# A change to a kernel

A Trainium2 kernel in Tile. Each change is traced through the code before it is run; then its result is given, and at the end why.

## The inputs

From the reference program:

~~~python
D_MODEL = 1024
BATCH = 1
SEQ = 512
DEPTH = 2
GRID_W = 64
CTX_LEN = 256
EPS = 1e-6
FOURIER_HEADS = 4
FOURIER_HEAD_DIM = D_MODEL // 8
FOURIER_WIDTH = FOURIER_HEADS * FOURIER_HEAD_DIM
HEAD_DIM = 64
N_Q_HEADS = (D_MODEL // 2) // HEAD_DIM
N_KV_HEADS = 2
GQA_GROUP = N_Q_HEADS // N_KV_HEADS
ATTN_WIDTH = N_Q_HEADS * HEAD_DIM
KV_WIDTH = N_KV_HEADS * HEAD_DIM
Q_END = FOURIER_WIDTH + ATTN_WIDTH
IN_WIDTH = Q_END + 2 * KV_WIDTH
MIX_WIDTH = FOURIER_WIDTH + ATTN_WIDTH
WINDOW = 128
BLOCK = 128
ROPE_THETA = 10000.0
POOL_WINDOWS = (2, 4, 8, 16)
POOL_GROUP = D_MODEL // len(POOL_WINDOWS)
FFN_HIDDEN = ((-(-8 * D_MODEL // 3)) + 255) // 256 * 256
N_EVEN = (DEPTH + 1) // 2
N_ODD = DEPTH // 2
kernel_name = "hybrid_fourier_window_pool_dit"
_drawn_inputs = setup_inputs
def setup_inputs(seed: int = 0) -> dict:
    key = jax.random.key(seed)
    ks = jax.random.split(key, 18)
    f32 = jnp.float32
    def nrm(k, shape, s=1.0):
        return s * jax.random.normal(k, shape, f32)
    return {
        'x': nrm(ks[0], (BATCH, SEQ, D_MODEL)),
        'c': nrm(ks[1], (BATCH, D_MODEL)),
        'ctx': nrm(ks[2], (BATCH, CTX_LEN, D_MODEL)),
        'c_ctx': nrm(ks[3], (D_MODEL,)),
        'ada_w': nrm(ks[4], (DEPTH, D_MODEL, 6 * D_MODEL), 0.5 * D_MODEL ** -0.5),
        'ada_b': nrm(ks[5], (DEPTH, 6 * D_MODEL), 0.02),
        'norm_mix_g': 1.0 + nrm(ks[6], (DEPTH, D_MODEL), 0.05),
        'norm_ffn_g': 1.0 + nrm(ks[7], (DEPTH, D_MODEL), 0.05),
        'mix_in_w': nrm(ks[8], (N_EVEN, D_MODEL, IN_WIDTH), D_MODEL ** -0.5),
        'mix_out_w': nrm(ks[9], (N_EVEN, MIX_WIDTH, D_MODEL), MIX_WIDTH ** -0.5),
        'attn_sink': nrm(ks[10], (N_EVEN, N_Q_HEADS), 0.5),
        'pool_w': nrm(ks[11], (N_ODD, len(POOL_WINDOWS), POOL_GROUP, POOL_GROUP), POOL_GROUP ** -0.5),
        'pool_scale': 1.0 + nrm(ks[12], (N_ODD, D_MODEL), 0.1),
        'ffn_w1': nrm(ks[13], (DEPTH, D_MODEL, FFN_HIDDEN), D_MODEL ** -0.5),
        'ffn_w3': nrm(ks[14], (DEPTH, D_MODEL, FFN_HIDDEN), D_MODEL ** -0.5),
        'ffn_w2': nrm(ks[15], (DEPTH, FFN_HIDDEN, D_MODEL), FFN_HIDDEN ** -0.5),
        'final_g': 1.0 + nrm(ks[16], (D_MODEL,), 0.05),
    }
def setup_inputs(seed=0):
    import zlib
    import numpy as np
    out = dict(_drawn_inputs(seed))
    spreads = {}
    factors = {'ctx': 3.798, 'norm_mix_g': 3.625, 'norm_ffn_g': 2.669, 'attn_sink': 8.0}
    for name, (base, spread) in spreads.items():
        noise = np.random.default_rng([zlib.crc32(name.encode()), seed]).standard_normal(out[name].shape)
        drawn = base * np.exp(spread * noise) if base else spread * noise
        out[name] = __import__('jax').numpy.asarray(drawn.astype(out[name].dtype))
    for name, factor in factors.items():
        out[name] = (out[name] * factor).astype(out[name].dtype)
    return out
~~~

## The kernel

This version passes the check below.

~~~python
from contextlib import ExitStack
import concourse.bass as bass
import concourse.tile as tile
from concourse import mybir
from concourse.masks import make_identity
from concourse._compat import with_exitstack
F32 = mybir.dt.float32
F32R = mybir.dt.float32r
BF16 = mybir.dt.bfloat16
AF = mybir.ActivationFunctionType
ALU = mybir.AluOpType
AX = mybir.AxisListType
PSUM = bass.MemoryType.PSUM
P = 128
T = 512
L = 256
KT = 8
D = 1024
NHID = 22
GROUPS = [(0, 8), (8, 8), (16, 6)]
EPS = 1e-6
WINS = (2, 4, 8, 16)
NEG = -1e38
TC_ARGS = {}
@with_exitstack
def kernel_body(
    ctx: ExitStack,
    tc: tile.TileContext,
    xT: bass.AP,
    cond: bass.AP,
    condR: bass.AP,
    ctxT: bass.AP,
    adaP: bass.AP,
    adaR: bass.AP,
    adaB: bass.AP,
    gains: bass.AP,
    sink: bass.AP,
    wa: bass.AP,
    wf: bass.AP,
    wo: bass.AP,
    wp: bass.AP,
    w1: bass.AP,
    w3: bass.AP,
    w2a: bass.AP,
    w2b: bass.AP,
    rope: bass.AP,
    dft: bass.AP,
    band: bass.AP,
    outT: bass.AP,
):
    nc = tc.nc
    cp = ctx.enter_context(tc.tile_pool(name="cp", bufs=1))
    wp_ = ctx.enter_context(tc.tile_pool(name="wp", bufs=3))
    mm = ctx.enter_context(tc.tile_pool(name="mm", bufs=3, space=PSUM))
    fl = ctx.enter_context(tc.tile_pool(name="fl", bufs=1, space=PSUM))
    ss = ctx.enter_context(tc.tile_pool(name="ss", bufs=2, space=PSUM))
    def act(out, in_, func=AF.Copy, **kw):
        return nc.scalar.activation(out=out, in_=in_, func=func, **kw)
    def f32(ap):
        return ap.bitcast(F32)
    cond_sb = cp.tile([P, KT, 2], F32, name="cond_sb")
    nc.sync.dma_start(out=cond_sb, in_=cond)
    h = cp.tile([P, KT, T], F32, name="h")
    for i in range(4):
        nc.sync.dma_start(out=h[:, 2 * i:2 * i + 2, :], in_=xT[:, 2 * i:2 * i + 2, :])
    adaB_sb = cp.tile([P, 2, 48], F32, name="adaB_sb")
    nc.sync.dma_start(out=adaB_sb, in_=adaB)
    g_sb = cp.tile([P, 6, KT], F32, name="g_sb")
    nc.sync.dma_start(out=g_sb, in_=gains)
    sink_sb = cp.tile([P, 8], F32, name="sink_sb")
    nc.sync.dma_start(out=sink_sb, in_=sink)
    ones = cp.tile([P, P], F32, name="ones")
    nc.vector.memset(ones, 1.0)
    eps = cp.tile([P, 1], F32, name="eps")
    nc.vector.memset(eps, EPS)
    ident = cp.tile([P, P], F32, name="ident")
    make_identity(nc, ident)
    identb = cp.tile([P, P], BF16, name="identb")
    nc.vector.tensor_copy(identb, ident)
    mask_f = wp_.tile([P, 2, P], F32, tag="whi", bufs=3, name="mask_f")
    nc.vector.memset(mask_f, 0.0)
    nc.gpsimd.affine_select(out=mask_f[:, 0, :], in_=mask_f[:, 0, :], pattern=[[1, P]],
                            compare_op=ALU.is_ge, fill=NEG, base=0, channel_multiplier=-1)
    nc.gpsimd.affine_select(out=mask_f[:, 1, :], in_=mask_f[:, 1, :], pattern=[[-1, P]],
                            compare_op=ALU.is_ge, fill=NEG, base=0, channel_multiplier=1)
    mask = cp.tile([P, 2, P], BF16, name="mask")
    nc.vector.tensor_copy(mask, mask_f)
    nsink = cp.tile([P, 8], F32, name="nsink")
    nc.vector.tensor_scalar_mul(nsink, sink_sb, -1.0)
    condB = cp.tile([P, D], F32, name="condB")
    nc.sync.dma_start(out=condB, in_=condR)
    act(condB, condB, AF.Silu)
    def raw_tile(n, name):
        return wp_.tile([P, n], F32, tag="raw", bufs=4, name=name)
    alt = {"pool": None, "n": 0}
    def load_split(src, n, name):
        raw = raw_tile(n, name + "_r")
        nc.sync.dma_start(out=raw, in_=src)
        pool, t = wp_, ""
        if alt["pool"] is not None:
            alt["n"] += 1
            if alt["n"] % 2 == 0:
                pool, t = alt["pool"], "2"
        hi = pool.tile([P, n], F32R, tag="whi" + t, bufs=3, name=name + "_h")
        act(hi, raw)
        lo = pool.tile([P, n], F32R, tag="wlo" + t, bufs=3, name=name + "_l")
        nc.vector.tensor_tensor(lo, raw, f32(hi), op=ALU.subtract)
        return hi, lo
    def passes(acc, w, m, start, stop):
        (wh, wl), (mh, ml) = w, m
        nc.tensor.matmul(acc, wh, mh, start=start, stop=False)
        nc.tensor.matmul(acc, wl, mh, start=False, stop=False)
        nc.tensor.matmul(acc, wh, ml, start=False, stop=stop)
    def ada_load(src, alloc):
        units = []
        for u in range(4):
            units.append(alloc())
            nc.sync.dma_start(out=units[-1], in_=src[:, 2 * u:2 * u + 2, :].rearrange("p k c -> p (k c)"))
        return units
    def ada_cols(rows, ps, ps2, nt, ncond):
        act(rows, ps)
        for t in range(nt):
            nc.tensor.transpose(ps2[:, t * P:(t + 1) * P], rows[:, t * P:(t + 1) * P], ident)
        red = cp.tile([P, nt, ncond], F32, tag=f"adared{nt}", bufs=2, name="red")
        v = ps2.rearrange("p (t g c) -> p t c g", t=nt, g=4, c=32)[:, :, 0:ncond, :]
        nc.vector.tensor_reduce(out=red, in_=v, op=ALU.add, axis=AX.X)
        return red
    ada = [cp.tile([P, 48], F32, name=f"ada{l}") for l in range(2)]
    def ada_cols_v(l, t0, n=8):
        for t in range(t0, t0 + n):
            r = raw_tile(1024, "ada_r")
            nc.sync.dma_start(out=r, in_=adaR[48 * l + t])
            nc.vector.scalar_tensor_tensor(out=r, in0=r, scalar=1.0, in1=condB, op0=ALU.mult, op1=ALU.mult,
                                           accum_out=ada[l][:, t:t + 1])
            if t == t0 + n - 1:
                nc.vector.tensor_tensor(ada[l][:, t0:t0 + n], ada[l][:, t0:t0 + n], adaB_sb[:, l, t0:t0 + n],
                                        op=ALU.add)
            yield
    def norm_rstd(pool, src, n, evac=False, banks=None, warm_at=1,
                  sq=("tmp", 8, "tmp", 8)):
        acc = None
        for kt in range(KT):
            s = pool.tile([P, n], F32, tag=sq[0], bufs=sq[1], name="sq") if kt else \
                pool.tile([P, n], F32, tag=sq[2], bufs=sq[3], name="sqa")
            if warm_at == KT - 1 and kt in (1, 4):
                nc.gpsimd.tensor_tensor(s, src[kt], src[kt], op=ALU.mult)
            else:
                act(s, src[kt], AF.Square)
            if kt == warm_at:
                warm = cp.tile([P, 1], F32, tag="warm", bufs=2, name="warm")
                act(warm, s[:, 0:1], AF.Sqrt)
            if acc is None:
                acc = s
            elif kt < KT - 1:
                nc.vector.tensor_tensor(acc, acc, s, op=ALU.add)
        nb = n // P
        R = 32 * nb
        ps = banks[0] if banks else mm.tile([P, 512], F32, tag="mm", name="nrm_ps")
        for m, src_ in enumerate((acc, s)):
            for b in range(nb):
                nc.tensor.matmul(ps[32 * b:32 * b + 32, 0:P], ones[:, 0:32], src_[:, b * P:(b + 1) * P],
                                 start=(m == 0), stop=(m == 1), tile_position=(0, 32 * b))
        std = cp.tile([P, P], F32, tag="std", bufs=2, name="std")
        act(std[:R], ps[:R, 0:P], AF.Sqrt, scale=1.0 / D, bias=eps[:R])
        rs = cp.tile([P, P], F32, tag="std", bufs=2, name="rs")
        nc.vector.reciprocal(out=rs[:R], in_=std[:R])
        bc = banks[1] if banks else mm.tile([P, 512], F32, tag="mm", name="bc_ps")
        for b in range(nb):
            nc.tensor.matmul(bc[:, b * P:(b + 1) * P], ident[:R, 32 * b:32 * b + 1].broadcast_to([R, P]), rs[:R],
                             start=True, stop=True)
        if not evac:
            return bc[:, :n]
        rstd = pool.tile([P, n], F32, tag="Uh" if n == T else "Ul", bufs=1, name="rstd")
        act(rstd, bc[:, :n])
        return rstd
    def norm_apply(pool, src, n, rstd, A, B, hi, lo):
        u = pool.tile([P, n], F32, tag="tmp", bufs=8, name="nrm_u")
        nc.vector.scalar_tensor_tensor(out=u, in0=src, scalar=A, in1=rstd, op0=ALU.mult, op1=ALU.mult)
        act(hi, u, AF.Identity, bias=B)
        nc.vector.scalar_tensor_tensor(out=lo, in0=u, scalar=B, in1=f32(hi), op0=ALU.add, op1=ALU.subtract)
    def scale_cols(l, t0, gi, name):
        a = cp.tile([P, KT], F32, name=name)
        nc.vector.scalar_tensor_tensor(out=a, in0=ada[l][:, t0:t0 + KT], scalar=1.0, in1=g_sb[:, gi, :],
                                       op0=ALU.add, op1=ALU.mult)
        return a
    with ExitStack() as es:
        pa = es.enter_context(tc.tile_pool(name="pa", bufs=1))
        pt = es.enter_context(tc.tile_pool(name="pt", bufs=2))
        def sl(name, n=512, dt=F32, tag="tmp", bufs=8):
            return pt.tile([P, n], dt, tag=tag, bufs=bufs, name=name)
        condS = sl("condS", n=256, tag="gr", bufs=1).rearrange("p (k c) -> p k c", k=KT)
        nc.vector.memset(condS, 0.0)
        act(condS[:, :, 0:2], cond_sb, AF.Silu)
        hv = [h[:, k, :] for k in range(KT)]
        rstd_x = norm_rstd(pt, hv, T, evac=True, warm_at=KT - 1)
        xn = []
        s1 = ss.tile([P, 1024], F32, tag="s", name="s_kv")
        s2 = ss.tile([P, 1024], F32, tag="s", name="s_cx")
        ctx_sb = [sl("ctx_sb", tag="ft", bufs=4) for _ in range(4)]
        ctx_v = [ctx_sb[k // 2][:, (k % 2) * L:(k % 2 + 1) * L] for k in range(KT)]
        XH = [sl("XH", n=4 * T, dt=F32R, tag="b8", bufs=4).rearrange("p (k t) -> p k t", k=4) for _ in range(2)]
        XL = [sl("XL", n=4 * T, dt=F32R, tag="b8", bufs=4).rearrange("p (k t) -> p k t", k=4) for _ in range(2)]
        perm_sb = pa.tile([P, P], F32, name="perm_sb")
        Ct = sl("Ct", tag="f", bufs=4)
        St = sl("St", tag="f", bufs=4)
        misc = s2[:, 512:1024]
        mcols, nu = [], [0]
        def unit():
            nu[0] += 1
            return raw_tile(512, "ada_q") if nu[0] % 3 == 0 else sl("ada_q", tag="q", bufs=8)
        adau = []
        def ada_rows(units, ps, n):
            for u, r in enumerate(units):
                for k in range(2):
                    kt = 2 * u + k
                    g = kt % 4
                    nc.tensor.matmul(ps[32 * g:32 * g + 32, :], condS[:, kt, :], r[:, k * n:(k + 1) * n],
                                     start=(kt < 4), stop=(kt >= 4), tile_position=(0, 32 * g))
        def modulation(kt):
            ps, ps2 = misc[:, 0:256], misc[:, 256:512]
            ada_rows(adau[kt], ps, 256)
            red = ada_cols(sl("rows", n=256), ps, ps2, 2, 2)
            m = cp.tile([P, 2, 2], F32, name=f"mcol{kt}")
            b = adaB_sb[:, 0, kt:kt + 9:8]
            nc.vector.tensor_tensor(m, red, b.unsqueeze(2).broadcast_to([P, 2, 2]), op=ALU.add)
            a = cp.tile([P, 2], F32, name=f"acol{kt}")
            nc.vector.tensor_scalar(a, m[:, 1, :], 1.0, g_sb[:, 0, kt:kt + 1], op0=ALU.add, op1=ALU.mult)
            mcols.append((a, m))
        wkv = []
        war = []
        def load_kt(kt):
            raw = sl("wa_r", n=774, tag="d3", bufs=8)[:, 0:768]
            adau.append(ada_load(adaP[kt], unit))
            nc.sync.dma_start(out=raw, in_=wa[kt])
            war.append(raw)
        def project_x(kt):
            raw = war[kt]
            a, m = mcols[kt]
            xh, xl = XH[kt // 4][:, kt % 4, :], XL[kt // 4][:, kt % 4, :]
            norm_apply(pt, h[:, kt, :], T, rstd_x, a[:, 0:1], m[:, 0, 0:1], xh, xl)
            xn.append((xh, xl))
            wh = wp_.tile([P, 512], F32R, tag="whi", bufs=3, name="wa_h")
            act(wh, raw[:, 0:512])
            wl = wp_.tile([P, 512], F32R, tag="wlo", bufs=3, name="wa_l")
            nc.vector.tensor_tensor(wl, raw[:, 0:512], f32(wh), op=ALU.subtract)
            if kt % 2 == 0:
                wkv.append([sl("wkv", n=640, dt=F32R, tag="p", bufs=10) for _ in range(2)])
            kh, kl = [t[:, (kt % 2) * 256:(kt % 2) * 256 + 256] for t in wkv[-1]]
            act(kh, raw[:, 512:768])
            nc.vector.tensor_tensor(kl, raw[:, 512:768], f32(kh), op=ALU.subtract)
            accs = [s1[:, 0:512], s1[:, 512:1024]] + qps
            for j in range(6):
                if j < 2:
                    w = (kh[:, j * P:(j + 1) * P], kl[:, j * P:(j + 1) * P])
                else:
                    w = (wh[:, (j - 2) * P:(j - 1) * P], wl[:, (j - 2) * P:(j - 1) * P])
                passes(accs[j], w, (xh, xl), kt == 0, kt == KT - 1)
        def project_ctx(kt):
            a, m = mcols[kt]
            ch, cl = sl("cnh", n=L, dt=F32R, tag="g", bufs=2), sl("cnl", n=L, dt=F32R, tag="f", bufs=4)
            norm_apply(pt, ctx_v[kt], L, rstd_c, a[:, 1:2], m[:, 0, 1:2], ch, cl)
            for j in range(2):
                c0 = (kt % 2) * 256 + j * P
                w = [t[:, c0:c0 + P] for t in wkv[kt // 2]]
                passes(s2[:, j * L:(j + 1) * L], w, (ch, cl), kt == 0 and j == 0, kt == KT - 1 and j == 1)
        for kt in range(3):
            load_kt(kt)
        modulation(0)
        qps = [mm.tile([P, 512], F32, tag="mm", name=f"q_ps{j}") for j in range(3)]
        qps.append(fl.tile([P, 512], F32, tag="fl", name="q_ps3"))
        modulation(1)
        for kt in range(KT):
            if kt + 3 < KT:
                load_kt(kt + 3)
            if kt + 2 < KT:
                modulation(kt + 2)
            project_x(kt)
            if kt == 3:
                for i in range(4):
                    nc.sync.dma_start(out=ctx_sb[i], in_=ctxT[:, 2 * i:2 * i + 2, :].rearrange("p k t -> p (k t)"))
                nc.sync.dma_start(out=perm_sb, in_=rope[:, 0:P])
                nc.sync.dma_start(out=Ct, in_=rope[:, P:P + 512])
                nc.sync.dma_start(out=St, in_=rope[:, P + 512:P + 1024])
            if kt == 5:
                rstd_c = norm_rstd(pt, ctx_v, L, evac=True, banks=(misc[:, 0:128], misc[:, 256:512]),
                                   sq=("g", 2, "f", 4))
            if kt == 6:
                for k in range(5):
                    project_ctx(k)
        for k in range(5, KT):
            project_ctx(k)
        r0s = []
        for src_ in [s1[:, 0:512]] + qps:
            r0 = sl("r_0", n=640, tag="p", bufs=10)
            act(r0[:, 0:512], src_)
            r0s.append(r0[:, 0:512])
        vt = [sl("vt"), sl("vt", n=L)]
        act(vt[0], s1[:, 512:1024])
        KH = [sl(f"KH{i}", n=774, dt=F32R, tag="d3", bufs=8) for i in range(2)]
        KL = [sl(f"KL{i}", n=774, dt=F32R, tag="d3", bufs=8) for i in range(2)]
        QS = [sl(f"QS{i}", dt=F32R, tag="q", bufs=8) for i in range(8)]
        VS = pa.tile([P, 6, 2, 64], F32, name="VS")
        def rot(r0, sw):
            nc.tensor.matmul(sw, perm_sb, r0, start=True, stop=True)
            t1 = sl("r_t1")
            nc.vector.tensor_tensor(t1, r0, Ct, op=ALU.mult)
            t2 = sl("r_t2")
            nc.vector.tensor_tensor(t2, sw, St, op=ALU.mult)
            r = sl("r_r")
            nc.vector.tensor_tensor(r, t1, t2, op=ALU.add)
            return r
        def split_k(src, c0, n):
            for kv in range(2):
                a, b = slice(64 * kv, 64 * kv + 64), slice(64 - 64 * kv, 128 - 64 * kv)
                act(KH[kv][a, c0:c0 + n], src[a, :])
                act(KH[kv][b, c0:c0 + n], src[a, :])
                nc.vector.tensor_tensor(KL[kv][a, c0:c0 + n], src[a, :], f32(KH[kv][a, c0:c0 + n]), op=ALU.subtract)
                act(KL[kv][b, c0:c0 + n], f32(KL[kv][a, c0:c0 + n]))
        swk = ss.tile([P, 1024], F32, tag="s", name="swk_ps")
        kr = rot(r0s[0], swk[:, 0:512])
        split_k(kr, 0, 512)
        act(vt[1], s2[:, 256:512])
        split_k(s2[:, 0:256], 512, 256)
        for j in range(4):
            if j % 2 == 0:
                sw2 = ss.tile([P, 1024], F32, tag="s", name="sw_ps")
            qr = rot(r0s[1 + j], sw2[:, (j % 2) * 512:(j % 2 + 1) * 512])
            for kv in range(2):
                a, b = slice(64 * kv, 64 * kv + 64), slice(64 - 64 * kv, 128 - 64 * kv)
                q = QS[4 * kv + j]
                act(q[a, :], qr[a, :])
                nc.vector.tensor_tensor(q[b, :], qr[a, :], f32(q[a, :]), op=ALU.subtract)
        for c in range(2):
            n = 4 if c == 0 else 2
            vp = mm.tile([P, 512], F32, tag="mm", name="v_ps")
            for b in range(n):
                nc.tensor.transpose(vp[:, b * P:(b + 1) * P], vt[c][:, b * P:(b + 1) * P], ident)
            act(VS[:, 4 * c:4 * c + n, :, :].rearrange("p b k d -> p (b k d)"), vp[:, :n * P])
        dh, dl = [], []
        for c0, n in ((0, 772), (772, 774)):
            dr = raw_tile(n, "dft_r")
            nc.sync.dma_start(out=dr, in_=dft[:, c0:c0 + n])
            a = sl("dh", n=774, dt=F32R, tag="d3", bufs=8)
            act(a[:, :n], dr)
            b = sl("dl", n=774, dt=F32R, tag="d3", bufs=8)
            nc.vector.tensor_tensor(b[:, :n], dr, f32(a[:, :n]), op=ALU.subtract)
            dh.append(a)
            dl.append(b)
        def dcon(t, c0, n, rows=P):
            return (dh[t][:rows, c0:c0 + n], dl[t][:rows, c0:c0 + n])
        CD, SD = dcon(0, 0, P), dcon(0, P, P)
        CE = [dcon(0, 256 + 258 * i, 258) for i in range(2)]
        SO = [dcon(1, 258 * i, 258) for i in range(2)]
        RW = dcon(1, 516, 258, rows=2)
        def fourier_in(i):
            fh, fl = load_split(wf[i], 1024, "wf")
            fp = mm.tile([P, 512], F32, tag="mm", name="f_ps")
            for kt in range(KT):
                s_ = slice(kt * P, (kt + 1) * P)
                passes(fp, (fh[:, s_], fl[:, s_]), xn[kt], kt == 0, kt == KT - 1)
            f = sl("f_sb", tag="f", bufs=4)
            act(f, fp)
            return f
        def fourier_dft(i, f):
            U = sl("U", n=514, tag="ft", bufs=4)
            nc.vector.memset(U[:, 257:259], 0.0)
            nc.vector.tensor_copy(U[:, 0:257:256], f[:, 0:257:256])
            nc.vector.tensor_tensor(U[:, 1:256], f[:, 1:256], f[:, 511:256:-1], op=ALU.add)
            nc.vector.tensor_tensor(U[:, 259:514], f[:, 1:256], f[:, 511:256:-1], op=ALU.subtract)
            uh = sl("Uh", n=514, dt=F32R, tag="Uh", bufs=1)
            act(uh, U)
            ul = sl("Ul", n=514, dt=F32R, tag="Ul", bufs=1)
            nc.vector.tensor_tensor(ul, U, f32(uh), op=ALU.subtract)
            gp = fl.tile([P, 512], F32, tag="fl", name="g_ps")
            for b in range(4):
                c0 = (0, 128, 258, 386)[b]
                passes(gp[:, b * P:(b + 1) * P], (uh[:, c0:c0 + P], ul[:, c0:c0 + P]), CD if b < 2 else SD, True, True)
            gh = sl("gh", dt=F32R, tag="g", bufs=2)
            gl = sl("gl", dt=F32R, tag="g", bufs=2)
            act(gh, gp)
            nc.vector.tensor_tensor(gl, gp, f32(gh), op=ALU.subtract)
            yield
            gq = fl.tile([P, 512], F32, tag="fl", name="gr_ps")
            passes(gq[0:2, 0:P], (uh[:, 256:258], ul[:, 256:258]), CD, True, True)
            rr = sl("rr", n=256, dt=F32R, tag="gr", bufs=1)
            rh, rl = rr[:, 0:P], rr[:, P:256]
            act(rh[0:2], gq[0:2, 0:P])
            nc.vector.tensor_tensor(rl[0:2], gq[0:2, 0:P], f32(rh[0:2]), op=ALU.subtract)
            yield
            ep = fl.tile([P, 512], F32, tag="fl", name="e_ps")
            for b in range(2):
                c = slice(b * P, (b + 1) * P)
                passes(ep[:, 0:258], (gh[:, c], gl[:, c]), CE[b], b == 0, False)
            passes(ep[:, 0:258], (rh[0:2], rl[0:2]), RW, False, True)
            e = sl("e_sb", n=258, tag="ft", bufs=4)
            act(e, ep[:, 0:258])
            yield
            op = fl.tile([P, 512], F32, tag="fl", name="o_ps")
            for b in range(2):
                c = slice((2 + b) * P, (3 + b) * P)
                passes(op[:, 0:258], (gh[:, c], gl[:, c]), SO[b], b == 0, b == 1)
            y = sl("y_sb", tag="ft", bufs=4)
            nc.vector.tensor_tensor(y[:, 0:256], e[:, 0:256], op[:, 0:256], op=ALU.subtract)
            nc.vector.tensor_tensor(y[:, 511:255:-1], e[:, 1:257], op[:, 1:257], op=ALU.add)
            act(YH[:, i, :], y)
            nc.gpsimd.tensor_tensor(YL[:, i, :], y, f32(YH[:, i, :]), op=ALU.subtract)
            yield
        us = [fourier_in(i) for i in range(4)]
        YH, YL, OH, OL = [sl(nm_, n=4 * T, dt=F32R, tag="b8", bufs=4).rearrange("p (k t) -> p k t", k=4)
                          for nm_ in ("YH", "YL", "OH", "OL")]
        def attn_scores(kv, i):
            blocks = [b for b in (i - 1, i, i + 1) if 0 <= b < 4]
            nb = len(blocks)
            b0 = blocks[0]
            lo_, hi_ = 512 - nb * P, 768
            nm = sl("nm", n=4, tag="nm", bufs=3)
            sm = sl("sm", n=4, tag="sm", bufs=3)
            Ps = []
            for j in range(4):
                hd = 4 * kv + j
                q = QS[hd][:, i * P:(i + 1) * P]
                sp = ss.tile([P, 1024], F32, tag="s", name="s_ps")
                for c, (k0, n) in ((lo_, (b0 * P, nb * P)), (512, (512, 256))):
                    nc.tensor.matmul(sp[:, c:c + n], q, KH[kv][:, k0:k0 + n], start=True, stop=False)
                    nc.tensor.matmul(sp[:, c:c + n], q, KL[kv][:, k0:k0 + n], start=False, stop=(c == 512))
                masks = [(b, 0 if b < i else 1) for b in blocks if b != i]
                for mi, (b, which) in enumerate(masks):
                    c = lo_ + (b - b0) * P
                    nc.tensor.matmul(sp[:, c:c + P], identb, mask[:, which, :], start=False,
                                     stop=(mi == len(masks) - 1))
                mx = sl("mx", n=1, tag="mx", bufs=4)
                nc.vector.tensor_reduce(out=mx, in_=sp[:, lo_:hi_], op=ALU.max, axis=AX.X)
                nc.vector.tensor_scalar(nm[:, j:j + 1], mx, -0.125, nsink[:, hd:hd + 1], op0=ALU.mult, op1=ALU.min)
                p = sl("p", n=640, tag="p", bufs=10)
                act(p[:, :hi_ - lo_], sp[:, lo_:hi_], AF.Exp, scale=0.125, bias=nm[:, j:j + 1],
                    accum_out=sm[:, j:j + 1])
                Ps.append(p)
                step()
            d4 = sl("d4", n=4, tag="d4", bufs=2)
            nc.vector.tensor_tensor(d4, nm, sink_sb[:, 4 * kv:4 * kv + 4], op=ALU.add)
            e4 = sl("e4", n=4, tag="e4", bufs=2)
            act(e4, d4, AF.Exp)
            s4 = sl("s4", n=4, tag="s4", bufs=2)
            nc.vector.tensor_tensor(s4, sm, e4, op=ALU.add)
            r4 = sl("r4", n=4, tag="r4", bufs=2)
            nc.vector.reciprocal(out=r4, in_=s4)
            for j in range(4):
                pj = Ps[j][:, :hi_ - lo_]
                if j > 1:
                    nc.vector.tensor_scalar_mul(pj, pj, r4[:, j:j + 1])
                else:
                    act(pj, pj, scale=r4[:, j:j + 1])
            return Ps, blocks
        def attn_out(i, Ps, blocks):
            kbs = blocks + [4, 5]
            ops = mm.tile([P, 512], F32, tag="mm", name="pv_ps")
            for n, kb in enumerate(kbs):
                ths = []
                for kv in range(2):
                    tp = mm.tile([P, 512], F32, tag="mm", name="t_ps")
                    for j in range(4):
                        nc.tensor.transpose(tp[:, j * P:(j + 1) * P], Ps[kv][j][:, n * P:(n + 1) * P], ident)
                    th = sl("th")
                    act(th, tp)
                    ths.append(th)
                for kv in range(2):
                    a = slice(64 * kv, 64 * kv + 64)
                    nc.tensor.matmul(ops[a, :], VS[:, kb, kv, :], ths[kv], start=(n == 0), stop=(n == len(kbs) - 1),
                                     tile_position=(0, 64 * kv))
                step()
            ov = ops.rearrange("p (j t) -> p j t", j=4)
            oh = OH[:, :, i * P:(i + 1) * P]
            act(oh, ov)
            nc.vector.tensor_tensor(OL[:, :, i * P:(i + 1) * P], ov, f32(oh), op=ALU.subtract)
        def mix_part(dt, half, mh, ml):
            wh, wl = load_split(wo[dt][:, half * 512:half * 512 + 512], 512, "wo")
            acc = (fl if half == 0 else mm).tile([P, 512], F32, tag="fl" if half == 0 else "mm", name="mo_ps")
            for k in range(4):
                s_ = slice(k * P, (k + 1) * P)
                passes(acc, (wh[:, s_], wl[:, s_]), (mh[:, k, :], ml[:, k, :]), k == 0, k == 3)
                if k == 3:
                    nc.vector.scalar_tensor_tensor(out=h[:, dt, :], in0=acc, scalar=ada[0][:, 16 + dt:17 + dt],
                                                   in1=h[:, dt, :], op0=ALU.mult, op1=ALU.add)
                yield
        def filler():
            for n in range(4):
                yield from fourier_dft(n, us[n])
            for dt in range(KT):
                yield from mix_part(dt, 0, YH, YL)
        def ada_filler():
            for t0 in (16, 24, 32):
                yield from ada_cols_v(0, t0)
        fill, fill2, nstep = filler(), ada_filler(), [0]
        def step():
            next(fill, None)
            nstep[0] += 1
            if nstep[0] % 2 == 0:
                next(fill2, None)
        pend = None
        for i in range(4):
            p0, blocks = attn_scores(0, i)
            if pend is not None:
                attn_out(*pend)
            p1, _ = attn_scores(1, i)
            pend = (i, (p0, p1), blocks)
        attn_out(*pend)
        for _ in fill:
            pass
        for _ in fill2:
            pass
        for dt in range(KT):
            for _ in mix_part(dt, 1, OH, OL):
                pass
    pf = ctx.enter_context(tc.tile_pool(name="pf", bufs=2))
    alt["pool"] = pf
    def sf(name, n=512, dt=F32, tag="tmp", bufs=8):
        return pf.tile([P, n], dt, tag=tag, bufs=bufs, name=name)
    def ada_filler1():
        for l, t0 in ((0, 40), (1, 0), (1, 8), (1, 16), (1, 24), (1, 32), (1, 40)):
            yield from ada_cols_v(l, t0)
    fill3 = ada_filler1()
    def ffn(l):
        A = scale_cols(l, 32, 2 + l, f"Af{l}")
        rstd = norm_rstd(pf, [h[:, k, :] for k in range(KT)], T)
        hn = []
        for kt in range(KT):
            hh, hl = sf("hnh", dt=F32R, tag="hn", bufs=16), sf("hnl", dt=F32R, tag="hn", bufs=16)
            norm_apply(pf, h[:, kt, :], T, rstd, A[:, kt:kt + 1], ada[l][:, 24 + kt:25 + kt], hh, hl)
            hn.append((hh, hl))
        for gi, (j0, nj) in enumerate(GROUPS):
            a = []
            for j in range(j0, j0 + nj):
                wA = load_split(w1[l, j], 1024, "w1")
                wB = load_split(w3[l, j], 1024, "w3")
                hp = ss.tile([P, 1024], F32, tag="s", name="h_ps")
                for kt in range(KT):
                    s_ = slice(kt * P, (kt + 1) * P)
                    for m, w in enumerate((wA, wB)):
                        passes(hp[:, m * 512:(m + 1) * 512], (w[0][:, s_], w[1][:, s_]), hn[kt], kt == 0, kt == KT - 1)
                si = sf("si")
                act(si, hp[:, 0:512], AF.Silu)
                av = sf("av")
                nc.vector.tensor_tensor(av, si, hp[:, 512:1024], op=ALU.mult)
                ah, al = sf("ah", dt=F32R, tag="a", bufs=20), sf("al", dt=F32R, tag="a", bufs=20)
                act(ah, av)
                nc.vector.tensor_tensor(al, av, f32(ah), op=ALU.subtract)
                a.append((ah, al))
                if l == 0:
                    for _ in range(3):
                        next(fill3, None)
            for dt in range(KT):
                src = w2a[l, gi, dt] if gi < 2 else w2b[l, dt]
                wh, wl = load_split(src, nj * P, "w2")
                acc = mm.tile([P, 512], F32, tag="mm", name="w2_ps")
                for j in range(nj):
                    s_ = slice(j * P, (j + 1) * P)
                    passes(acc, (wh[:, s_], wl[:, s_]), a[j], j == 0, j == nj - 1)
                nc.vector.scalar_tensor_tensor(out=h[:, dt, :], in0=acc, scalar=ada[l][:, 40 + dt:41 + dt],
                                               in1=h[:, dt, :], op0=ALU.mult, op1=ALU.add)
    ffn(0)
    bh = pf.tile([P, 1664], F32R, tag="bh", bufs=1, name="bh")
    bl = pf.tile([P, 1664], F32R, tag="bl", bufs=1, name="bl")
    for c in range(2):
        cs = slice(832 * c, 832 * c + 832)
        br = raw_tile(832, "band_r")
        nc.sync.dma_start(out=br, in_=band[:, cs])
        act(bh[:, cs], br)
        nc.vector.tensor_tensor(bl[:, cs], br, f32(bh[:, cs]), op=ALU.subtract)
    A1 = scale_cols(1, 8, 1, "Am1")
    G1 = cp.tile([P, KT], F32, name="G1")
    nc.vector.tensor_tensor(G1, ada[1][:, 16:24], g_sb[:, 5, :], op=ALU.mult)
    rstd = norm_rstd(pf, [h[:, k, :] for k in range(KT)], T)
    zerob = pf.tile([P, T], BF16, tag="zerob", bufs=1, name="zerob")
    nc.vector.memset(zerob, 0.0)
    for g in range(4):
        if g % 2 == 0:
            wph, wpl = load_split(wp[g // 2], 1024, "wp")
        xs = []
        for t in range(2):
            kt = 2 * g + t
            xh, xl = sf("pxh", dt=F32R, tag="hn", bufs=16), sf("pxl", dt=F32R, tag="hn", bufs=16)
            norm_apply(pf, h[:, kt, :], T, rstd, A1[:, kt:kt + 1], ada[1][:, kt:kt + 1], xh, xl)
            xs.append((xh, xl))
        zp = ss.tile([P, 1024], F32, tag="s", name="z_ps")
        zs = []
        for half in range(2):
            for b in range(2 * half, 2 * half + 2):
                acc = zp[:, b * 256:(b + 1) * 256]
                for k in range(2):
                    c0 = (g % 2) * 512 + k * 256
                    w = (wph[:, c0:c0 + 256], wpl[:, c0:c0 + 256])
                    x_ = (xs[k][0][:, b * P:(b + 1) * P], xs[k][1][:, b * P:(b + 1) * P])
                    passes(acc, x_, w, k == 0, k == 1)
            zh, zl = sf("zh", dt=F32R, tag="a", bufs=20), sf("zl", dt=F32R, tag="a", bufs=20)
            act(zh, zp[:, half * 512:half * 512 + 512])
            nc.vector.tensor_tensor(zl, zp[:, half * 512:half * 512 + 512], f32(zh), op=ALU.subtract)
            zs.append((zh, zl))
        for t in range(2):
            dt = 2 * g + t
            acc = mm.tile([P, 512], F32, tag="mm", name="pl_ps")
            nc.tensor.matmul(acc, identb, zerob, start=True, stop=False)
            for b in range(4):
                zh, zl = zs[b // 2]
                c0 = (b % 2) * 256 + t * P
                t0, t1, o0 = ((0, 136, 0), (120, 264, 136), (248, 392, 136), (376, 512, 280))[b]
                o0 += 416 * g
                bm = (bh[:, o0:o0 + t1 - t0], bl[:, o0:o0 + t1 - t0])
                passes(acc[:, t0:t1], (zh[:, c0:c0 + P], zl[:, c0:c0 + P]), bm, False, b == 3)
            nc.vector.scalar_tensor_tensor(out=h[:, dt, :], in0=acc, scalar=G1[:, dt:dt + 1],
                                           in1=h[:, dt, :], op0=ALU.mult, op1=ALU.add)
    ffn(1)
    rstd = norm_rstd(pf, [h[:, k, :] for k in range(KT)], T)
    for kt in range(KT):
        o = sf("fo", tag="fo", bufs=4)
        nc.vector.scalar_tensor_tensor(out=o, in0=h[:, kt, :], scalar=g_sb[:, 4, kt:kt + 1], in1=rstd,
                                       op0=ALU.mult, op1=ALU.mult)
        nc.sync.dma_start(out=outT[kt], in_=o)
def _host_layout(i):
    import numpy as np
    f = np.float32
    c_ = np.ascontiguousarray
    def kt_major(a):
        return c_(a.reshape(-1, P, a.shape[-1]).transpose(1, 0, 2))
    def unit(a):
        k, m = a.shape
        return c_(a.reshape(k // P, P, m // P, P).transpose(2, 1, 0, 3)).reshape(m // P, P, k)
    def cols(a):
        return c_(a.reshape(-1, P).T)
    o = {}
    o["xT"] = kt_major(i["x"][0].T)
    o["cond"] = c_(np.stack([cols(i["c"][0]), cols(i["c_ctx"])], axis=-1))
    o["condR"] = c_(np.broadcast_to(i["c"][0][None, :], (P, D)))
    o["ctxT"] = kt_major(i["ctx"][0].T)
    aw = i["ada_w"]
    a0 = aw[0].reshape(KT, P, 6144).transpose(1, 0, 2)
    o["adaP"] = c_(np.stack([np.concatenate(
        [a0[:, :, P * q:P * q + P], a0[:, :, 1024 + P * q:1024 + P * q + P]], axis=2) for q in range(KT)]))
    o["adaR"] = c_(aw.transpose(0, 2, 1)).reshape(96, P, D)
    o["adaB"] = c_(i["ada_b"].reshape(2, 48, P).transpose(2, 0, 1))
    o["gains"] = c_(np.stack([cols(i["norm_mix_g"][0]), cols(i["norm_mix_g"][1]), cols(i["norm_ffn_g"][0]),
                              cols(i["norm_ffn_g"][1]), cols(i["final_g"]), cols(i["pool_scale"][0])], axis=1))
    o["sink"] = c_(np.broadcast_to(i["attn_sink"][0][None, :], (P, 8)))
    w = i["mix_in_w"][0]
    qc = []
    for j in range(4):
        qc += [w[:, 512 + 64 * j:576 + 64 * j], w[:, 768 + 64 * j:832 + 64 * j]]
    o["wa"] = c_(np.concatenate(qc + [w[:, 1024:1152], w[:, 1152:1280]], axis=1)).reshape(KT, P, 768)
    o["wf"] = unit(w[:, 0:512])
    m = i["mix_out_w"][0]
    rows = [m[0:512]]
    for j in range(4):
        rows += [m[512 + 64 * j:576 + 64 * j], m[768 + 64 * j:832 + 64 * j]]
    o["wo"] = unit(np.concatenate(rows, axis=0))
    pw = i["pool_w"][0].reshape(2, 2, 2, P, 256)
    o["wp"] = c_(pw.transpose(0, 3, 1, 2, 4)).reshape(2, P, 1024)
    o["w1"] = c_(np.stack([unit(i["ffn_w1"][l]) for l in range(2)]))
    o["w3"] = c_(np.stack([unit(i["ffn_w3"][l]) for l in range(2)]))
    w2 = i["ffn_w2"]
    o["w2a"] = c_(np.stack([np.stack([unit(w2[l][1024 * g:1024 * g + 1024]) for g in range(2)]) for l in range(2)]))
    o["w2b"] = c_(np.stack([unit(w2[l][2048:]) for l in range(2)]))
    t = np.arange(T)
    inv = (f(10000.0) ** (-np.arange(16, dtype=f) / f(16))).astype(f)
    ang = np.concatenate([(t // 64).astype(f)[:, None] * inv[None], (t % 64).astype(f)[:, None] * inv[None]], axis=1)
    cosv, sinv = np.cos(ang).astype(f), np.sin(ang).astype(f)
    d = np.arange(P) % 64
    sign = np.where(d % 2 == 0, f(-1), f(1))
    perm = np.zeros((P, P), f)
    perm[np.arange(P), np.arange(P) ^ 1] = 1
    o["rope"] = c_(np.concatenate([perm, cosv[:, d // 2].T, sinv[:, d // 2].T * sign[:, None]], axis=1).astype(f))
    dd = np.outer(np.arange(P), np.arange(P)) % P
    cd, sd = np.cos(2 * np.pi * dd / P), np.sin(2 * np.pi * dd / P)
    nk = np.outer(np.arange(257), np.arange(258)) % T
    ce, so = np.cos(2 * np.pi * nk / T) / 256, np.sin(2 * np.pi * nk / T) / 256
    rw = np.zeros((P, 258))
    rw[0] = ce[256]
    o["dft"] = c_(np.concatenate([cd, sd, ce[0:P], ce[P:256], so[0:P], so[P:256], rw], axis=1).astype(f))
    bands = []
    for w_ in WINS:
        lo, hi = np.clip(t - w_ // 2, 0, T), np.clip(t + w_ // 2, 0, T)
        inside = (t[:, None] >= lo[None, :]) & (t[:, None] < hi[None, :])
        m_ = np.where(inside, 1.0 / (hi - lo)[None, :], 0.0) - np.eye(T)
        bands += [m_[0:128, 0:136], m_[128:256, 120:264], m_[384:512, 376:512]]
    o["band"] = c_(np.concatenate(bands, axis=1).astype(f))
    return o
def kernel(**inputs):
    import numpy as _np
    import concourse.bacc as _bacc
    import concourse.tile as _tile
    from concourse import mybir as _mybir
    from concourse.bass_utils import run_bass_kernel_spmd as _run
    host = _host_layout({k: _np.asarray(v) for k, v in inputs.items()})
    nc = _bacc.Bacc("TRN2", target_bir_lowering=False, num_devices=1)
    arrays, args = {}, []
    for name, a in host.items():
        arrays[f"in_{name}_dram"] = a
        args.append(nc.dram_tensor(f"in_{name}_dram", a.shape, _mybir.dt.from_np(a.dtype), kind="ExternalInput").ap())
    args.append(nc.dram_tensor("out_0_dram", (KT, P, T), _mybir.dt.from_np(_np.dtype("float32")),
                               kind="ExternalOutput").ap())
    with _tile.TileContext(nc, **TC_ARGS) as tc:
        kernel_body(tc, *args)
    r = _run(nc, [arrays], core_ids=[0])
    got = r.results[0]["out_0_dram"]
    return _np.ascontiguousarray(got.reshape(D, T).T).reshape(1, T, D)
~~~

## The check

Each version is built for the chip and then run in the instruction-level simulator with its race detector on. The run must end, and the outputs must be finite and agree with the reference within bounds. A version can fail by a data race, a semaphore race, a deadlock, NaN or inf, wrong values, a read of memory that it has not written, or a refusal by the build. The simulator fills memory that was never written with NaN and refuses most reads of bytes that still belong to an earlier tile. Tile gives a tile its slot at its first write; tiles of one tag take their slots in the order in which the code first writes them, while other ready work may be reordered; a deadlock over slots is found when the kernel is built.

## Change 1, to the kernel above

~~~diff
--- before.py
+++ after.py
@@ -263,6 +263,7 @@
                 c0 = (kt % 2) * 256 + j * P
                 w = [t[:, c0:c0 + P] for t in wkv[kt // 2]]
                 passes(s2[:, j * L:(j + 1) * L], w, (ch, cl), kt == 0 and j == 0, kt == KT - 1 and j == 1)
+        g1 = ada_cols_v(0, 16)
         for kt in range(3):
             load_kt(kt)
         modulation(0)
@@ -275,6 +276,9 @@
             if kt + 2 < KT:
                 modulation(kt + 2)
             project_x(kt)
+            if kt >= 4:
+                next(g1)
+                next(g1)
             if kt == 3:
                 for i in range(4):
                     nc.sync.dma_start(out=ctx_sb[i], in_=ctxT[:, 2 * i:2 * i + 2, :].rearrange("p k t -> p (k t)"))
@@ -353,11 +357,11 @@
         SO = [dcon(1, 258 * i, 258) for i in range(2)]
         RW = dcon(1, 516, 258, rows=2)
         def fourier_in(i):
-            fh, fl = load_split(wf[i], 1024, "wf")
-            fp = mm.tile([P, 512], F32, tag="mm", name="f_ps")
+            fh, flo = load_split(wf[i], 1024, "wf")
+            fp = fl.tile([P, 512], F32, tag="fl", name="f_ps")
             for kt in range(KT):
                 s_ = slice(kt * P, (kt + 1) * P)
-                passes(fp, (fh[:, s_], fl[:, s_]), xn[kt], kt == 0, kt == KT - 1)
+                passes(fp, (fh[:, s_], flo[:, s_]), xn[kt], kt == 0, kt == KT - 1)
             f = sl("f_sb", tag="f", bufs=4)
             act(f, fp)
             return f
@@ -405,7 +409,6 @@
             act(YH[:, i, :], y)
             nc.gpsimd.tensor_tensor(YL[:, i, :], y, f32(YH[:, i, :]), op=ALU.subtract)
             yield
-        us = [fourier_in(i) for i in range(4)]
         YH, YL, OH, OL = [sl(nm_, n=4 * T, dt=F32R, tag="b8", bufs=4).rearrange("p (k t) -> p k t", k=4)
                           for nm_ in ("YH", "YL", "OH", "OL")]
         def attn_scores(kv, i):
@@ -483,12 +486,16 @@
                                                    in1=h[:, dt, :], op0=ALU.mult, op1=ALU.add)
                 yield
         def filler():
+            us = []
+            for n in range(4):
+                us.append(fourier_in(n))
+                yield
             for n in range(4):
                 yield from fourier_dft(n, us[n])
             for dt in range(KT):
                 yield from mix_part(dt, 0, YH, YL)
         def ada_filler():
-            for t0 in (16, 24, 32):
+            for t0 in (24, 32):
                 yield from ada_cols_v(0, t0)
         fill, fill2, nstep = filler(), ada_filler(), [0]
         def step():
~~~

### Trace

1. The diff, hunk by hunk.
   - Hunk 1: creates generator `g1 = ada_cols_v(0, 16)`.
   - Hunk 2: two `next(g1)` after `project_x(kt)` for kt >= 4. Touches tag "raw", the sync queue, Vector, `ada[0]` columns 16..23.
   - Hunk 3: `fourier_in` renames its low half to `flo`; the accumulator moves from pool `mm` (3 banks) to pool `fl`, tag "fl", 1 bank.
   - Hunk 4: removes the eager `us = [fourier_in(i) ...]` before YH, YL, OH, OL (tag "b8").
   - Hunk 5: `filler` runs four `fourier_in`, one per step; `ada_filler` drops t0=16.

2. Hunk 1. A generator body does not run until its first `next`. `ada_cols_v` reads `condB`, `adaR` and `adaB_sb`; `condB` is written by a DMA and by `act(condB, condB, AF.Silu)` at the top. All are written before kt=4.

3. Hunk 2, trip count. kt = 4, 5, 6, 7 gives 8 `next` calls. The generator has n=8 trips and yields after each: calls 1 and 2 do t=16, 17; calls 7 and 8 do t=22, 23. On t=23 the test `t == t0 + n - 1` holds, and the bias add over columns 16..23 comes before the `yield`. So no StopIteration arises, and the bias is added in the eighth call.

4. Can the "raw" tag lock up? It has 4 slots. `unit()` takes one for every third unit: numbers 3; 6; 9, 12; 15; 18; 21, 24; 27; 30 for kt 0..7. The last, unit 30, is written by `load_kt(7)` at kt=4, before the first `ada_r`. At the first `next`, raw units of adau[0..6] already have all readers in code, since `modulation(6)` precedes it. Only unit 30 waits, for `modulation(7)` at kt=5. The first two `ada_r` may take slots whose releases hang on earlier modulations. At the third, `modulation(7)` is already in code. Each `ada_r` is freed by its own `scalar_tensor_tensor`, which needs only `condB`. No cycle. The ctx and rope DMAs are issued at kt=3, ahead of these on the sync queue. The slot is already 1024 wide because the tag takes its maximum, so no growth.

5. Operands of the added Vector work: r and condB are [P, 1024] in SBUF, both starting at partition 0, with accum_out a [P,1] column of `ada[0]`. The Trainium skill's VectorE page warns that a same-engine read after write needs a wait; the bias add reads columns just accumulated. Both accesses name the `ada[0]` tile, so Tile's dependency tracking sees them and places the semaphore.

6. Hunk 3, the name. In the old body `fl` was local, holding the low weights. Now `fh, flo = load_split(...)` leaves `fl` unassigned in that function, so `fl.tile` reaches the enclosing PSUM pool. `passes` takes `flo[:, s_]`. No remaining line in `fourier_in` reads `fl` as weights. `op` and `fp` do not rebind it either.

7. Who shares the "fl" bank? q_ps3 is first, evacuated by `act(r0[:, 0:512], src_)`. Then fp0..fp3, each evacuated by `act(f, fp)` inside the same call; then g, gr, e, o per dft and mo_ps for half 0. All of these after q_ps3 are made by one generator, sequentially. Does any live accumulator cross a `yield` while another is requested? mix_part yields between k=0..3 with its acc open, but the next "fl" tile comes only after k=3 is evacuated. Half 1 uses `mm`. fp is [P,512] F32 = 2048 bytes, one bank, start at kt=0 and stop at kt=7; per the Trainium skill's PSUM page first_mm clears that bank's bits only, and no other open group lies there. Scores sit in `ss`, pv_ps and t_ps in `mm`. So the placement holds, and the open pv_ps does not compete with fp for slots.

8. Hunk 4, tag "b8", 4 slots held by XH x2 and XL x2. Now the Fourier reads of `xn` happen inside the attention loop. Is a successor written before those reads in code order? Steps 1..4 all fall in `attn_scores(0, 0)`, and `fourier_in(0..3)` are emitted there. Steps 5..8 are dft(0); YH and YL are first written at step 8. OH is first written at the end of `attn_out(0)`, after 4+4+4 score steps and 4 output steps (kbs = 0, 1, 4, 5), step 16. All four X tiles have their last reader at step 4, so no successor waits on a later reader.

9. Tag "f", 4 slots. Holders before: Ct, St and cl / sqa tiles. Last rot is before the steps, so Ct and St end there. The four f_sb take four slots; f0 is read at step 5, f3 at step 17. No later tile uses "f". No demand for a fifth.

10. Tags "whi"/"wlo" (3 each) and "raw" in the filler: each `fourier_in` uses its split within one call; ada_r at even steps likewise. The mask_f and wa_h tiles were all read earlier. `alt["pool"]` is still None here, so `load_split` stays in `wp_`. A weight wait therefore ends with an earlier call's matmuls.

11. Hunk 5, generator lengths. fill now has 4 + 16 + 32 = 52 items against 32 + 18 = 50 steps; `for _ in fill` drains the last two before the half 1 loop. fill2 has 16 items and 25 turns, so it finishes. `us` is local to `filler`, appended before `us[n]` is read. Is the gate column ready for mix_part at step 21 on? It reads `ada[0][:, 16+dt]`, written by g1 long before. Columns 24..39 are first read in ffn(0), after fill2 drains.

12. Values: the same products in the same kt order go into fp, and each modulation column is computed once: 16..23 by g1, 24..39 by fill2, 40.. by fill3. No column is skipped or doubled. The h updates use unchanged expressions.

13. Weighing: slots, bank, names and generator counts all close. The riskiest new access is the late read of XH/XL against the reuse of their "b8" slots by YH; `us.append(fourier_in(n))` for all four n precedes `fourier_dft(0, ...)`, which closes it. The single "fl" bank is closed by `act(f, fp)` in the same call. The expected outcome is a version that builds, ends and agrees with the reference.

Verdict before the run: it passes the check (chance of passing: 92 in 100).

### Result

The version passed the check.

## Why change 1 passed

A near version read memory that it had not written, or went out of bounds:

~~~text
RuntimeError: Attempt to read data for sbuf tensor ada0_109 (id: 19) accessed memory that's uninitialized
~~~

From that version to this one:

~~~diff
--- before.py
+++ after.py
@@ -264,4 +264,5 @@
                 w = [t[:, c0:c0 + P] for t in wkv[kt // 2]]
                 passes(s2[:, j * L:(j + 1) * L], w, (ch, cl), kt == 0 and j == 0, kt == KT - 1 and j == 1)
+        g1 = ada_cols_v(0, 16)
         for kt in range(3):
             load_kt(kt)
@@ -276,4 +277,7 @@
                 modulation(kt + 2)
             project_x(kt)
+            if kt >= 4:
+                next(g1)
+                next(g1)
             if kt == 3:
                 for i in range(4):
@@ -492,9 +496,9 @@
                 yield from mix_part(dt, 0, YH, YL)
         def ada_filler():
-            for t0 in (16, 24, 32):
+            for t0 in (24, 32):
                 yield from ada_cols_v(0, t0)
         fill, fill2, nstep = filler(), ada_filler(), [0]
         def step():
-            return
+            next(fill, None)
             nstep[0] += 1
             if nstep[0] % 2 == 0:
~~~

The easiest place to break was the gate column of half 0 in `mix_part`: `scalar=ada[0][:, 16 + dt:17 + dt]`. Its eight columns must be accumulated and biased earlier in code order.

Here `g1 = ada_cols_v(0, 16)` is advanced twice at each of kt 4, 5, 6 and 7. That makes 8 calls for 8 trips, with the bias add inside the eighth, all before attention. `mix_part` first reads the gate at item 24 of `fill` (4 + 16 items, then k == 3).

The near version had no `g1`, and its `step()` began with `return`, so neither generator moved during attention. `for _ in fill` then ran the whole filler, `mix_part` included, before `for _ in fill2` had written any column of `ada[0]`. The message names tensor `ada0_109`, which fits `name=f"ada{l}"`. It does not name the reader, which is likely this `scalar_tensor_tensor`.

The deciding rule comes from the code and the stated check: program order decides what is written before a read, and most reads of never-written bytes are refused, the one in the message among them. The original kernel was protected by its live `step()`: eight `fill2` items by step 16, first gate read at step 20.

The late reads of `xn` also hold. All four `fourier_in` calls fall in steps 1 to 4, and `YH` is first written at step 8.

The trace in hindsight. The forecast was right. Step 11 decided it for the risk the near version exposed: the gate columns come from `g1` before `mix_part` reads them. Step 3 supplied the count of 8 calls with the bias in the eighth. Step 13 ranked the "b8" reuse as riskiest instead, and that doubt was also closed correctly in step 8.

Recounted: 32 score steps plus 18 output steps give 50; `fill` has 52 items; `fill2` has 16 items and 25 turns; raw units are 3, 6, 9, 12, 15, 18, 21, 24, 27, 30. 

The result settles the "raw" slot doubt of step 4 and the single "fl" bank of step 7 for the build and simulator. A chip run is not run.

To carry over. When a change moves work into, or out of, interleaved generators, count the items each one has consumed at the first read of a shared tile such as `ada[0]`. Include the order in which leftover generators are drained.
